# A change to a kernel

A Trainium2 kernel in raw Bass. Each change is traced through the code before it is run; then its result is given, and at the end why.

## The inputs

From the reference program:

~~~python
D_MODEL = 1024
BATCH = 1
SEQ = 512
DEPTH = 2
CHUNK = 64
N_META = 16
N_A_LAYERS = DEPTH // 2
N_B_LAYERS = DEPTH - N_A_LAYERS
CONV_W = 3
HEAD_DIM = 64
N_HEADS = D_MODEL // (2 * HEAD_DIM)
ROT_DIM = HEAD_DIM // 4
ROPE_THETA = 500000.0
Q_BLOCK = 128
N_GROUPS = 4
EXPERTS_PER_GROUP = 8
N_EXPERTS = N_GROUPS * EXPERTS_PER_GROUP
TOP_K = 2
D_EXPERT = 512
ROW_BLOCK = 128
EPS = 1e-6
kernel_name = "yoco_shortconv_diffattn_hiermoe"
_drawn_inputs = setup_inputs
def setup_inputs(seed: int = 0) -> dict:
    key = jax.random.key(seed)
    ks = jax.random.split(key, 24)
    d, f, e = D_MODEL, D_EXPERT, N_EXPERTS
    nrm = lambda k, shp, s: jax.random.normal(k, shp, jnp.float32) * s
    gain = lambda k, shp: 1.0 + 0.02 * jax.random.normal(k, shp, jnp.float32)
    return {
        "x": jax.random.normal(ks[0], (BATCH, SEQ, d), jnp.float32),
        "meta_tokens": nrm(ks[1], (N_META, d), 1.0),
        "a_norm": gain(ks[2], (N_A_LAYERS, d)),
        "a_w_in": nrm(ks[3], (N_A_LAYERS, d, 3 * d), d ** -0.5),
        "a_conv": nrm(ks[4], (N_A_LAYERS, CONV_W, d), CONV_W ** -0.5),
        "a_w_out": nrm(ks[5], (N_A_LAYERS, d, d), d ** -0.5),
        "kv_norm": gain(ks[6], (d,)),
        "w_kv": nrm(ks[7], (d, 2 * d), d ** -0.5),
        "b_norm": gain(ks[8], (N_B_LAYERS, d)),
        "b_w_q": nrm(ks[9], (N_B_LAYERS, d, d), d ** -0.5),
        "b_lambda": nrm(ks[10], (N_B_LAYERS, 4, HEAD_DIM), 0.1),
        "b_subln": gain(ks[11], (N_B_LAYERS, 2 * HEAD_DIM)),
        "b_w_out": nrm(ks[12], (N_B_LAYERS, d, d), d ** -0.5),
        "ffn_norm": gain(ks[13], (DEPTH, d)),
        "r_group": nrm(ks[14], (DEPTH, d, N_GROUPS), d ** -0.5),
        "r_group_b": nrm(ks[15], (DEPTH, N_GROUPS), 0.01),
        "r_expert": nrm(ks[16], (DEPTH, d, e), d ** -0.5),
        "r_expert_b": nrm(ks[17], (DEPTH, e), 0.01),
        "e_gate": nrm(ks[18], (DEPTH, e, d, f), d ** -0.5),
        "e_up": nrm(ks[19], (DEPTH, e, d, f), d ** -0.5),
        "e_down": nrm(ks[20], (DEPTH, e, f, d), f ** -0.5),
        "final_norm": gain(ks[21], (d,)),
    }
def setup_inputs(seed=0):
    import zlib
    import numpy as np
    out = dict(_drawn_inputs(seed))
    spreads = {}
    factors = {'b_norm': 3.684,
     'b_subln': 4.117,
     'r_group_b': 8.0,
     'r_expert_b': 3.019,
     'final_norm': 2.749}
    for name, (base, spread) in spreads.items():
        noise = np.random.default_rng([zlib.crc32(name.encode()), seed]).standard_normal(out[name].shape)
        drawn = base * np.exp(spread * noise) if base else spread * noise
        out[name] = __import__('jax').numpy.asarray(drawn.astype(out[name].dtype))
    for name, factor in factors.items():
        out[name] = (out[name] * factor).astype(out[name].dtype)
    return out
~~~

## The kernel

This version passes the check below. Parts that the changes do not touch are left out, as marked.

~~~python
import math
from contextlib import ExitStack
# ... lines 3 to 8 stand in the diff
ACT = mybir.ActivationFunctionType
AX = mybir.AxisListType.X
P = 128
D = 1024
KC = D // P
SEQ, META = 512, 16
NX = SEQ // P
LEN = SEQ + META
HALF = LEN // 2
W = 512
FE = 512
FC = FE // P
G, EPG = 4, 8
E = G * EPG
HD, NH = 64, 8
# ... lines 24 to 26 left out
C = 64
NBLK = -(-LEN // C)
SPREAD = 1024
EMPTY = 4 * SPREAD
DH = D // 2
MAXMORE = 16
# ... lines 33 to 45 stand in the diff
for _name, _n in (("ident", P), ("upper", P), ("ones", P), ("iota", E), ("iota100", EPG),
                  ("more", (NBLK - 1) * E), ("cos", 5 * ROT), ("sin", 5 * ROT), ("row", 10), ("slot", C), ("half", 1), ("head", 1), ("eps", 1), ("minus_half", NH)):
# ... lines 48 to 50 left out
def rows(t):
    return P if t < NX else META
def cols(t):
    return (META + t * P, META + (t + 1) * P) if t < NX else (0, META)
class Tally:
    def __init__(self, eng, sem):
        self.eng, self.sem, self.n = eng, sem, 0
    def order(self, ins):
        ins.then_inc(self.sem, 1)
        self.n += 1
        self.eng.wait_ge(self.sem, self.n)
def build(nc, x, meta_tokens, a_norm, a_w_in, a_conv, a_w_out, kv_norm, w_kv, b_norm, b_w_q, b_lambda, b_subln,
          b_w_out, ffn_norm, r_group, r_group_b, r_expert, r_expert_b, e_gate, e_up, e_down, final_norm, table, out):
    with ExitStack() as ctx:
        def sb(name, shape, dt=F32):
            return ctx.enter_context(nc.sbuf_tensor(name, shape, dt))
        def sem(name):
            return ctx.enter_context(nc.semaphore(name))
        hn_dram = [nc.dram_tensor(f"hn_rows{l}", [(LEN, SEQ)[l], D], F32).ap() for l in range(2)]
# ... lines 70 to 79 stand in the diff
        gain = sb("gain", [P, 5, KC])
        block_gain = sb("block_gain", [P, 2, KC])
        conv = sb("conv", [P, 3 * KC])
        wr = sb("wr", [P, 2, KC, G + E])
        rbias = sb("rbias", [P, 2, G + E])
# ... lines 85 to 88 left out
        gate = sb("gate", [P, 2, NX + 1])
# ... lines 90 to 99 left out
        actT = act17[:, :].rearrange("p (k n) -> p k n", k=KC)
# ... lines 101 to 110 left out
        before = act17[:, 1024:1216].rearrange("p (c n) -> p c n", n=E)
# ... lines 112 to 118 left out
        kT = arena[:, 0:KC * LEN].rearrange("p (k n) -> p k n", k=KC)
        V = arena[:, KC * LEN:KC * LEN + 5 * D].rearrange("p (t n) -> p t n", n=D)
        third = arena[:, KC * LEN + 5 * D:]
        actT2 = third.rearrange("p (k n) -> p k n", k=KC)
        more_w = arena[:, 0:3 * UNIT].rearrange("p (u n) -> p u n", u=3)
        tail = arena[:, 3 * UNIT:]
        src_more = tail[:, 0:(NBLK - 1) * E].bitcast(U32)
        dst_more = tail[:, 256:256 + (NBLK - 1) * E].bitcast(U32)
        row_of = tail[:, 512:832].rearrange("p (c n) -> p c n", n=E)
# ... lines 128 to 134 stand in the diff
        va = KC * LEN
# ... lines 136 to 141 stand in the diff
        q_pad = h[:, NX, 0:4 * P].rearrange("p (b c n) -> p b c n", b=2, c=2)
        final_gain = knat[:, :, :].rearrange("p b n -> p (b n)")
# ... lines 144 to 152 left out
        ps = ctx.enter_context(nc.psum_tensor("ps", [P, 8, W], F32))
        flat = ps[:, :, :].rearrange("p b n -> p (b n)")
# ... lines 155 to 157 left out
        ring_landed = [sem(f"ring_landed{s}") for s in range(RING)]
        unit_used = sem("unit_used")
# ... lines 160 to 165 stand in the diff
        rstd_ready = sem("rstd_ready")
        turned = [sem(f"turned{n}") for n in range(4)]
        turned_out = [sem(f"turned_out{n}") for n in range(4)]
        in_done, c_copied, u_taken, b_taken = sem("in_done"), sem("c_copied"), sem("u_taken"), sem("b_taken")
# ... lines 170 to 199 left out
        scores_done, max_ready, exp_done = sem("scores_done"), sem("max_ready"), sem("exp_done")
# ... lines 201 to 203 left out
        o_turned, oT_copied = sem("o_turned"), sem("oT_copied")
        final_landed, final_ready = sem("final_landed"), sem("final_ready")
        stored = [sem(f"stored{b}") for b in range(2)]
        block = ctx.enter_context(nc.Block())
# ... lines 208 to 216 stand in the diff
            return META + P * (i + 1)
        def score_view(n):
            i = STEPS[n][0]
# ... lines 220 to 230 stand in the diff
            eng.wait_ge(more_known, layer + 1)
            return eng.value_load(n_more_i[0:1, 0:1], min_val=0, max_val=MAXMORE)
        @block.sync
        def _(sp):
            free_at = {}
            def unit(n, src, **k):
                if n >= RING:
# ... lines 238 to 243 stand in the diff
            for t in range(1, NX):
# ... lines 245 to 247 left out
            for f in range(2):
                for s, part in enumerate((1, 2, 0)):
# ... lines 250 to 256 stand in the diff
                    sp.dma_start(dst.rearrange("p (k n) -> p k n", k=FC), w.rearrange("(f p) n -> p f n", p=P)).then_inc(landing, 16)
                else:
                    sp.dma_start(dst.rearrange("p (a m) -> p a m", a=2),
                                 w.rearrange("(a p c) n -> p a (c n)", a=2, c=KC // 2)).then_inc(landing, 16)
            def experts(layer):
# ... lines 262 to 269 stand in the diff
                                sp.wait_ge(unit_used, q * 6 + (U_MOE[layer] - 6 + 3 * u + done[part]))
                            expert_load(layer, part, bass.ds(q * 2 + u, 1), ring[:, n % RING, :], ring_landed[n % RING])
                            free_at[n % RING] = U_MOE[layer] + 3 * (E - 2 + u) + done[part]
# ... lines 273 to 276 left out
                with sp.If(more > 0):
                    sp.wait_ge(more_steps[layer], MORE_STEPS)
# ... lines 279 to 285 stand in the diff
            wkv = w_kv.rearrange("(p k) n -> p k n", k=KC)
            for f in range(4):
# ... lines 288 to 300 stand in the diff
            for t in range(NX):
# ... lines 302 to 306 left out
        def _(pool):
            def alone():
                pool.sem_inc(passed, 1)
# ... lines 310 to 379 left out
            pool.wait_ge(proj_done, len(JOBS))
            nc.gpsimd.memset(metaT, 0.0).then_inc(pads_clear, 1)
            nc.gpsimd.memset(q_pad, 0.0).then_inc(pads_clear, 1)
            pool.wait_ge(pads_clear, 2)
            pool.wait_ge(rot_copied, len(ROT_JOBS))
            for n, (i, hh) in enumerate(STEPS):
# ... lines 386 to 392 stand in the diff
                    root_heads(n // NH - 1)
            pool.wait_ge(q_padded, 2 * len(STEPS))
            root_heads(NX - 1)
            moe(1)
        @block.scalar
        def _(act):
            step = Tally(act, act_step)
            for i, g in enumerate((ffn_norm[0], kv_norm, ffn_norm[1], b_norm[0])):
                act.dma_start(gain[:, 1 + i, :], g.rearrange("(p k) -> p k", k=KC)).then_inc(param_landed, 16)
# ... lines 402 to 418 left out
            def norm_tile(phase, t):
                r = rows(t)
                if t >= 2:
                    act.wait_ge(turned[phase], t - 1)
                    if phase in (1, 3):
                        act.wait_ge(hn_stored[(phase - 1) // 2][t % 2], 16 * (t // 2))
# ... lines 425 to 442 stand in the diff
                    act.wait_ge(shifted, 2 * layer + k + 1)
                    e_view = (cand[:, 0:tiles_of(layer), 0:G], rv[:, 3, 0:tiles_of(layer)])[k]
                    nc.scalar.activation(e_view, e_view, ACT.Exp).then_inc(exped, 1)
                def pair(q, first):
                    for u in range(2):
                        base = U_MOE[layer] + 3 * u
                        act.wait_ge(unit_used, q * 6 + base + 2)
                        nc.scalar.activation(silu[:, u, :], ps[:, 2 + u, 0:FE // 2], ACT.Silu).then_inc(silu_ready, 1)
                        act.wait_ge(hidden_turned, E * layer + q * 2 + u + 1)
                        nc.scalar.copy(hT[:, u, :], ps[:, 4 + u, 0:FE // 2]).then_inc(hT_ready, 1)
                        act.wait_ge(unit_used, q * 6 + base + 3)
                        if not first:
                            act.wait_ge(scattered[layer][u], q * 16)
                        nc.scalar.copy(y_out[:, u, :], ps[:, 6 + u, :]).then_inc(y_ready, 1)
                pair(0, True)
                with act.Fori(1, PAIRS) as q:
                    pair(q, False)
                more = load_more(act, layer)
                with act.If(more > 0):
                    act.wait_ge(scattered[layer][0], 16 * PAIRS)
                    with act.Fori(0, more) as b:
                        act.wait_ge(more_up[layer], b + 1)
                        nc.scalar.activation(silu[:, 0, :], ps[:, 2, 0:FE // 2], ACT.Silu).then_inc(more_silu[layer], 1)
                        act.wait_ge(more_h_turned[layer], b + 1)
                        nc.scalar.copy(hT[:, 0, :], ps[:, 4, 0:FE // 2]).then_inc(more_hT[layer], 1)
                        act.wait_ge(more_down[layer], b + 2)
# ... lines 469 to 477 stand in the diff
            for p, (kind, f, t) in enumerate(JOBS):
                r = rows(t)
                act.wait_ge(proj_done, p + 1)
                if kind == "v":
                    if f == 0 and t == NX:
                        act.wait_ge(v_cleared, 1)
                    dst = V[0:r, t, f * W:(f + 1) * W]
                else:
                    n = ROT_JOBS.index(p)
                    if n >= 2:
# ... lines 488 to 493 stand in the diff
                if n >= 2:
# ... lines 495 to 497 left out
                nc.scalar.copy(probT[n % 2][:, 0:(i + 1) * P], flat[:, 4 * W:4 * W + (i + 1) * P]).then_inc(aT_copied, 1)
                nc.scalar.copy(metaT[0:META, n % 2, :], flat[0:META, 5 * W:5 * W + P]).then_inc(aT_copied, 1)
            def copy_o(i):
# ... lines 501 to 503 left out
                nc.scalar.copy(nat[:, i % 2, :], flat[:, 6 * W:8 * W]).then_inc(o_copied, 1)
# ... lines 505 to 510 left out
            for n, (i, hh) in enumerate(STEPS):
# ... lines 512 to 516 left out
                for c in range(2):
                    act.wait_ge(max_ready, 2 * n + c + 1)
                    nc.scalar.activation(prob[:, n % 3, c, 0:keys(i)], s[:, c, :], ACT.Exp, bias=small[:, 4 + 2 * (n % 2) + c:5 + 2 * (n % 2) + c],
# ... lines 520 to 528 stand in the diff
                if t >= 2:
                    act.wait_ge(stored[t % 2], 16 * (t // 2))
                root_mean_square(4, t)
# ... lines 532 to 585 stand in the diff
                pe.wait_ge(turned_out[1 + 2 * layer], t + 1)
                a = cols(t)[0]
                for k in range(KC):
                    last = mm(ps[0:r, 2, t * (G + E):(t + 1) * (G + E)], actT[:, k, a:a + r], wr[:, layer, k, :],
                              start=(k == 0), stop=(k == KC - 1))
                last.then_inc(logits_done, 1)
            def gate_up(b, pair_w):
                for k in range(KC):
                    a, c = divmod(k, KC // 2)
                    x = xT[:, b, (2 * c + a) * C:(2 * c + a + 1) * C]
                    for f in range(2):
                        w = pair_w[:, :, k * FE + f * FE // 2:k * FE + (f + 1) * FE // 2]
                        last = mm(ps[f * C:(f + 1) * C, 2 + b, :].rearrange("p (g n) -> p g n", g=2), x, w, start=(k == 0), stop=(k == KC - 1))
# ... lines 599 to 604 left out
            def turn_hidden(b):
                pe.sem_inc(passed, 1)
                for c in range(2):
                    last = nc.tensor.transpose(ps[:, 4 + b, c * P:(c + 1) * P], hidden[:, b, c * P:(c + 1) * P], ident)
                return last
            def down(b, w):
                for f in range(FC):
                    a, c = divmod(f, 2)
                    for o in range(2):
                        last = mm(ps[o * C:(o + 1) * C, 6 + b, :], hT[:, b, (2 * c + a) * C:(2 * c + a + 1) * C],
                                  w[:, f * D + o * DH:f * D + (o + 1) * DH], start=(f == 0), stop=(f == FC - 1))
                return last
            def table_rows(column, nt):
                for n in range(2 * nt):
                    for f in range(2):
# ... lines 620 to 640 stand in the diff
                span = (nt + 1) * E
                mm(ps[:, 3, 0:span], cst("upper"), member[:, 0:nt + 1, :].rearrange("p t e -> p (t e)"), start=True, stop=False)
                mm(ps[:, 3, 0:span], cst("ones"), before[:, 0:nt + 1, :].rearrange("p t e -> p (t e)"), start=False, stop=True
# ... lines 644 to 646 left out
                def pair(q, first, last_pair):
                    for u in range(2):
                        (gs, gv), (us, uv), (ds, dv) = (expert_unit(layer, q, u, part) for part in ("gate", "up", "down"))
                        pe.wait_ge(ring_landed[gs], gv)
                        pe.wait_ge(ring_landed[us], uv)
# ... lines 652 to 670 left out
                with pe.If(more > 0):
# ... lines 672 to 676 left out
                    with pe.Fori(0, more) as b:
# ... lines 678 to 683 left out
                        turn_hidden(0).then_inc(more_h_turned[layer], 1)
# ... lines 685 to 709 stand in the diff
                pe.wait_ge(roped, n + 1)
                if n >= 2:
                    pe.wait_ge(rot_copied, n - 1)
# ... lines 713 to 725 stand in the diff
            while nrot < len(ROT_JOBS):
                turn_rot(nrot)
                nrot += 1
            def scores(n):
                i, hh = STEPS[n]
# ... lines 731 to 750 left out
            def weigh(n):
# ... lines 752 to 757 left out
                for j in range(i + 1):
                    last = mm(o, probT[n % 2][:, j * P:(j + 1) * P], V[:, j, hh * P:(hh + 1) * P], start=False, stop=(j == i))
                last.then_inc(av_done, 1)
            def turn_o(i):
                pe.wait_ge(o_ready, i + 1)
                for k in range(KC):
                    last = nc.tensor.transpose(flat[:, 4 * W + k * P:4 * W + (k + 1) * P], nat[:, i % 2, k * P:(k + 1) * P], ident)
                last.then_inc(o_turned, 1)
            pe.wait_ge(rot_copied, len(ROT_JOBS))
            pe.wait_ge(proj_copied, len(JOBS))
            last_n = len(STEPS) - 1
# ... lines 769 to 774 stand in the diff
                    pe.wait_ge(oT_copied, n // NH)
                if 2 <= n <= last_n + 2:
                    turn_a(n - 2)
                if n >= 3:
                    weigh(n - 3)
# ... lines 780 to 786 stand in the diff
            step = Tally(dve, dve_step)
            order = step.order
            def rstd_tile(phase, t):
                r = rows(t)
                dve.wait_ge(squared, 5 * phase + t + 1)
                v.reciprocal(rstd[0:r, t:t + 1], ssq[0:r, t:t + 1]).then_inc(rstd_ready, 1)
            def gained(dst, t, g):
# ... lines 794 to 804 stand in the diff
            lp = stage_lam.rearrange("p (a b d) -> p a b d", a=2, b=2)
            order(v.tensor_tensor(lp[:, :, 0, :], lp[:, :, 0, :], lp[:, :, 1, :], ALU.mult))
            v.tensor_reduce(lam[:, 0:2], lp[:, :, 0, :], AX, ALU.add).then_inc(lam_ready, 1)
# ... lines 808 to 828 stand in the diff
                order(v.tensor_reduce(top, vals, AX, ALU.max))
                order(v.tensor_tensor(tmp, vals, bcast(top, width, 2), ALU.is_equal))
                order(v.scalar_tensor_tensor(tmp, tmp, -100.0, bcast(cst("iota100")[:, 0:width], n, 1), ALU.mult, ALU.add))
                order(v.tensor_reduce(index, tmp, AX, ALU.min))
                order(v.tensor_tensor(onehot, iota, bcast(index, width, 2), ALU.is_equal))
            def moe(layer):
                nt = tiles_of(layer)
                ph = 1 + 2 * layer
                def add_tile(t):
                    r, b = rows(t), 4 + 2 * (t % 2)
                    dve.wait_ge(out_done, (NX + 1) * layer + t + 1)
                    v.tensor_tensor(h[0:r, t, :], h[0:r, t, :], flat[0:r, b * W:(b + 2) * W], ALU.add).then_inc(mixed, 1)
                def norm_rest(t):
                    rstd_tile(ph, t)
# ... lines 843 to 848 stand in the diff
                lg = ps[:, 2, 0:nt * (G + E)].rearrange("p (t n) -> p t n", t=nt)
# ... lines 850 to 940 left out
                with dve.If(more > 0):
# ... lines 942 to 968 left out
                    with dve.Fori(0, more) as b:
# ... lines 970 to 972 left out
                        v.tensor_tensor(hidden[:, 0, :], silu[:, 0, :], ps[:, 2, FE // 2:], ALU.mult).then_inc(more_hidden[layer], 1)
                dve.nop()
            def combine(layer, t):
                r = rows(t)
                dve.wait_ge(y_landed[layer][t], 32)
                order(v.scalar_tensor_tensor(h[0:r, t, :], y_in(t, 0), gate[0:r, 0, t:t + 1], h[0:r, t, :], ALU.mult, ALU.add))
# ... lines 979 to 991 stand in the diff
                r = rows(t)
                dve.wait_ge(proj_copied, p + 1)
                if n:
                    dve.wait_ge(roped, n)
                X = knat[0:r, n % 2, :].rearrange("p (g d) -> p g d", d=HD)[:, :, 0:ROT]
                A = rope[0:r, 0:8 * ROT].rearrange("p (g d) -> p g d", g=8)
                B = rope[0:r, 8 * ROT:16 * ROT].rearrange("p (g d) -> p g d", g=8)
                cc = bcast(cst("cos", r)[:, t * ROT:(t + 1) * ROT], 8, 1)
                ss = bcast(cst("sin", r)[:, t * ROT:(t + 1) * ROT], 8, 1)
                hr = ROT // 2
                order(v.tensor_tensor(A, X, cc, ALU.mult))
                order(v.tensor_tensor(B[:, :, 0:hr], X[:, :, hr:], ss[:, :, 0:hr], ALU.mult))
                order(v.tensor_tensor(B[:, :, hr:], X[:, :, 0:hr], ss[:, :, hr:], ALU.mult))
                v.tensor_tensor(X, A, B, ALU.add).then_inc(roped, 1)
            def take_rot(n):
# ... lines 1007 to 1019 stand in the diff
            order(v.tensor_scalar(lam[:, 5:6], lam[:, 4:5], -LAM_INIT, None, ALU.add))
            def maxima(n):
                i = STEPS[n][0]
                s = score_view(n)
                for c0, c1 in ((0, 2),) if i < NX - 1 else ((0, 1), (1, 2)):
                    dve.wait_ge(scores_done, 2 * n + c1)
# ... lines 1026 to 1050 left out
            def take_o(i):
                dve.wait_ge(o_turned, i + 1)
                v.tensor_scalar(actT[:, :, i * P:(i + 1) * P], flat[:, 4 * W:6 * W].rearrange("p (k n) -> p k n", k=KC), subln[:, :], None,
                                ALU.mult).then_inc(oT_copied, 1)
            for n in range(len(STEPS)):
                maxima(n)
                if n >= 1:
                    difference(n - 1)
                if n >= NH and n % NH == 4:
                    mean_heads(n // NH - 1)
                if n >= NH and n % NH == 5:
# ... lines 1062 to 1071 stand in the diff
                combine(1, t)
# ... lines 1073 to 1124 left out
~~~

## The check

Each version is built for the chip and then run in the instruction-level simulator with its race detector on. The run must end, and the outputs must be finite and agree with the reference within bounds. A version can fail by a data race, a semaphore race, a deadlock, NaN or inf, wrong values, a read of memory that it has not written, or a refusal by the build. The simulator fills memory that was never written with NaN and refuses most reads of bytes that still belong to an earlier tile.

## Change 1, to the kernel above

~~~diff
--- before.py
+++ after.py
@@ -3,6 +3,7 @@
 import concourse.bass as bass
 from concourse import mybir
 F32 = mybir.dt.float32
+F32R = mybir.dt.float32r
 U32 = mybir.dt.uint32
 I32 = mybir.dt.int32
 ALU = mybir.AluOpType
@@ -33,13 +34,20 @@
 MORE_STEPS = 2 * MAXMORE + 4
 RING = 6
 UNIT = KC * W
-U_IN, U_AOUT, U_MOE0 = 0, 6, 8
-U_KV = U_MOE0 + 3 * E
-U_Q = U_KV + 4
-U_BOUT = U_Q + 2
-U_MOE1 = U_BOUT + 2
+U_IN, U_AOUT = 0, 6
+U_MOE0 = U_AOUT + 4
+U_KVQ = U_MOE0 + 3 * E
+U_QT = U_KVQ + 12
+U_BOUT = U_QT + 1
+U_MOE1 = U_BOUT + 4
 U_MOE = (U_MOE0, U_MOE1)
-ORDER = (("down", "gate", "up"), ("gate", "up", "down"))
+ORDER = ("gate", "up", "down")
+assert all((U_MOE[l] + 3 * u) % RING < RING - 1 for l in range(2) for u in range(2))
+QUARTERS = 4
+S_IN, S_AOUT = 0, 3 * KC
+S_KVQ = S_AOUT + 2 * QUARTERS
+S_BOUT = S_KVQ + 6 * QUARTERS
+T_OUT, T_KVQ, T_BOUT = NX + 1, 2 * (NX + 1), 3 * (NX + 1)
 PAIRS = E // 2
 CONST = {}
 _at = 0
@@ -70,10 +78,14 @@
         y_dram = [nc.dram_tensor(f"expert_rows{l}", [2 * SPREAD, D], F32).ap() for l in range(2)]
         hn_halves = [a.rearrange("r (a n) -> (r a) n", a=2) for a in hn_dram]
         y_halves = [a.rearrange("r (a n) -> (r a) n", a=2) for a in y_dram]
+        with ExitStack() as names:
+            parts = [names.enter_context(nc.sbuf_tensor(f"parts{i}", [P, n], F32R))
+                     for i, n in enumerate([UNIT] * RING + [KC * LEN, KC * LEN, (NX + 1) * D, KC * LEN])]
+        ring_parts, (act17_parts, front_parts, middle_parts, third_parts) = parts[:RING], parts[RING:]
         ring = sb("ring", [P, RING, UNIT])
-        h = sb("h", [P, NX + 1, D])
         act17 = sb("act17", [P, KC * LEN])
         arena = sb("arena", [P, 2 * KC * LEN + (NX + 1) * D])
+        h = sb("h", [P, NX + 1, D])
         nat = sb("nat", [P, 2, D])
         knat = sb("knat", [P, 2, W])
         const = sb("const", [P, NCONST])
@@ -128,7 +140,7 @@
         rank_of = tail[:, 832:842]
         rank_b = tail[:, 842:852]
         tab_more = act17[:, 0:3 * 256].rearrange("p (c n) -> p c n", c=3)
-        stage = arena[:, 0:1600]
+        stage = knat[:, :, :].rearrange("p b n -> p (b n)")
         stage_r = stage[:, 0:2 * KC * (G + E)].rearrange("p (l n) -> p l n", l=2)
         stage_lam = stage[:, 576:832]
         stage_conv = stage[0:3 * KC, 832:960]
@@ -136,6 +148,12 @@
         c_gate = arena[:, va:va + 2 * LEN].rearrange("p (b n) -> p b n", b=2)
         cu = arena[:, va + 2 * LEN:va + 3 * LEN + 2]
         z = arena[:, va + 3 * LEN + 2:va + 4 * LEN + 2]
+        chunks = lambda ap: ap.rearrange("p (k n) -> p k n", k=KC)
+        act17_low = chunks(act17_parts[:, :])
+        front_high = chunks(front_parts[:, :])
+        third_part = chunks(third_parts[:, :])
+        w_high = middle_parts[:, 4 * LEN + 2:4 * LEN + 2 + 2 * UNIT // 4].rearrange("p (b k n) -> p b k n", b=2, k=KC)
+        qT = chunks(ring[:, U_QT % RING, :])
         prob = third[:, 0:6 * LEN].rearrange("p (b c n) -> p b c n", b=3, c=2)
         probT = (h[:, NX, 4 * P:8 * P], third[:, 6 * LEN:6 * LEN + 4 * P])
         metaT = third[:, 6 * LEN + 4 * P:6 * LEN + 6 * P].rearrange("p (b n) -> p b n", b=2)
@@ -160,6 +178,8 @@
         passed = sem("passed")
         dve_step, act_step = sem("dve_step"), sem("act_step")
         params_ready, conv_turned, conv_ready = sem("params_ready"), sem("conv_turned"), sem("conv_ready")
+        w_high_ready, w_low_ready = sem("w_high_ready"), sem("w_low_ready")
+        act_high_ready, act_low_ready = sem("act_high_ready"), sem("act_low_ready")
         lam_ready, lam_exp = sem("lam_ready"), sem("lam_exp")
         squared = sem("squared")
         scaled = sem("scaled")
@@ -208,9 +228,17 @@
         N_PARAM = 17
         def tiles_of(layer):
             return NX + 1 if layer == 0 else NX
+        A_OUT_AT = {KC - 3: (0,), KC - 2: (1,), KC - 1: (2, 3)}
+        SPLIT_ORDER = [0, 1]
+        for j in range(KC):
+            SPLIT_ORDER += [i for i in range(3 * j + 2, 3 * j + 5) if i < S_AOUT] + [S_AOUT + q for q in A_OUT_AT.get(j, ())]
+        SPLIT_ORDER += list(range(S_AOUT + QUARTERS, S_BOUT + 2 * QUARTERS))
+        SPLITS = {i: n + 1 for n, i in enumerate(SPLIT_ORDER)}
+        B_OUT_AT = {16 + i: S_BOUT + i for i in range(2 * QUARTERS)}
         JOBS = ([("k", f, t) for f in range(2) for t in range(NX + 1)]
                 + [("v", f, t) for f in range(2) for t in range(NX + 1)]
                 + [("q", f, t) for f in range(2) for t in range(NX)])
+        SPLIT_AFTER = {5 * u + q: S_KVQ + (u + 1) * QUARTERS + q for u in range(5) for q in range(QUARTERS)}
         ROT_JOBS = [p for p, j in enumerate(JOBS) if j[0] != "v"]
         STEPS = [(i, hh) for i in range(NX) for hh in range(NH)]
         def keys(i):
@@ -220,11 +248,35 @@
             if i < NX - 1:
                 return ps[:, 2 * (n % 2):2 * (n % 2) + 2, 0:keys(i)]
             return flat[:, 0:4 * W].rearrange("p (c n) -> p c n", c=2)[:, :, 0:keys(i)]
+        MADE = {m + 1 for m in range(U_AOUT, U_MOE0, 2)} | {m + 1 for m in range(U_KVQ, U_QT, 2)} | {m + 1 for m in range(U_BOUT, U_MOE1, 2)} | {U_QT}
+        def landing(n):
+            return 16 * sum(m not in MADE for m in range(n % RING, n + 1, RING))
         def landed(eng, n):
-            eng.wait_ge(ring_landed[n % RING], 16 * (n // RING + 1))
+            eng.wait_ge(ring_landed[n % RING], landing(n))
+        def weight_piece(i):
+            if i < S_AOUT:
+                j, s = divmod(i, 3)
+                n = U_IN + 3 * (j // 4) + s
+                at = lambda ap: chunks(ap)[:, :, (j % 4) * P:(j % 4 + 1) * P]
+                return at(ring[:, n % RING, :]), at(ring_parts[n % RING][:, :]), w_high[:, i % 2], n, None
+            base, first = (U_AOUT, S_AOUT) if i < S_KVQ else (U_KVQ, S_KVQ) if i < S_BOUT else (U_BOUT, S_BOUT)
+            f, q = divmod(i - first, QUARTERS)
+            n = base + 2 * f
+            a, b = q * UNIT // QUARTERS, (q + 1) * UNIT // QUARTERS
+            return ring[:, n % RING, a:b], ring_parts[n % RING][:, a:b], ring_parts[(n + 1) % RING][:, a:b], n, n + 1
+        def act_tile(i):
+            group, t = divmod(i, NX + 1)
+            a, b = cols(t)
+            if group == 3:
+                a, b = t * P, (t + 1) * P
+            src = (actT, actT2, flat[:, 0:KC * P].rearrange("p (k n) -> p k n", k=KC), actT)[group]
+            src = src[:, :, 0:rows(t)] if group == 2 else src[:, :, a:b]
+            high = (front_high, front_high, third_part, front_high)[group][:, :, a:b]
+            low = (act17_low, third_part, act17_low, act17_low)[group][:, :, a:b]
+            return src, high, low
         def expert_unit(layer, q, u, part):
-            n = U_MOE[layer] + 3 * u + ORDER[layer].index(part)
-            return n % RING, 16 * (n // RING + 1) + 16 * q
+            n = U_MOE[layer] + 3 * u + ORDER.index(part)
+            return n % RING, landing(n) + 16 * q
         def bcast(ap, n, at):
             return ap.unsqueeze(at).to_broadcast([*ap.shape[:at], n, *ap.shape[at:]])
         def load_more(eng, layer):
@@ -238,6 +290,9 @@
                     sp.wait_ge(unit_used, free_at[n % RING])
                 free_at[n % RING] = n + 1
                 sp.dma_start(ring[:, n % RING, :].rearrange("p (k n) -> p k n", **k), src).then_inc(ring_landed[n % RING], 16)
+            def split_unit(n, src):
+                unit(n, src, k=KC)
+                free_at[(n + 1) % RING] = n + 2
             sp.dma_start(h[:, 0, :], x[0, 0:P, :]).then_inc(x_landed[0], 16)
             sp.dma_start(const[:, :], table).then_inc(const_landed, 16)
             sp.dma_start(gain[:, 0, :], a_norm[0].rearrange("(p k) -> p k", k=KC)).then_inc(const_landed, 16)
@@ -250,7 +305,7 @@
                     unit(U_IN + 3 * f + s, w_in[:, :, part * D + f * W:part * D + (f + 1) * W], k=KC)
             w_o = a_w_out[0].rearrange("(k p) n -> p k n", p=P)
             for f in range(2):
-                unit(U_AOUT + f, w_o[:, :, f * W:(f + 1) * W], k=KC)
+                split_unit(U_AOUT + 2 * f, w_o[:, :, f * W:(f + 1) * W])
             def expert_load(layer, part, ex, dst, landing):
                 w = {"gate": e_gate, "up": e_up, "down": e_down}[part][layer, ex].rearrange("o a b -> (o a) b")
                 if part == "down":
@@ -262,8 +317,8 @@
                 done = {"gate": 2, "up": 2, "down": 3}
                 def pair(q, first):
                     for u in range(2):
-                        for part in ORDER[layer] if first else ("gate", "up", "down"):
-                            n = U_MOE[layer] + 3 * u + ORDER[layer].index(part)
+                        for j, part in enumerate(ORDER):
+                            n = U_MOE[layer] + 3 * u + j
                             if first:
                                 sp.wait_ge(unit_used, free_at[n % RING])
                             else:
@@ -279,7 +334,7 @@
                     with sp.Fori(0, more) as b:
                         ex = sp.value_load(more_i[0:1, 1, bass.ds(b, 1)], min_val=0, max_val=E - 1)
                         sp.wait_ge(more_down[layer], b + 1)
-                        for j, part in enumerate(ORDER[1]):
+                        for j, part in enumerate(ORDER):
                             expert_load(layer, part, bass.ds(ex, 1), more_w[:, j, :], more_w_landed[layer])
                 sp.nop()
             experts(0)
@@ -288,13 +343,14 @@
                 if f == 1:
                     for t in range(NX + 1):
                         sp.wait_ge(y_landed[0][t], 32)
-                unit(U_KV + f, wkv[:, :, f * W:(f + 1) * W], k=KC)
+                split_unit(U_KVQ + 2 * f, wkv[:, :, f * W:(f + 1) * W])
             wq = b_w_q[0].rearrange("(p k) n -> p k n", k=KC)
             for f in range(2):
-                unit(U_Q + f, wq[:, :, f * W:(f + 1) * W], k=KC)
+                split_unit(U_KVQ + 8 + 2 * f, wq[:, :, f * W:(f + 1) * W])
+            free_at[U_QT % RING] = U_QT + 1
             wo = b_w_out[0].rearrange("(k p) n -> p k n", p=P)
             for f in range(2):
-                unit(U_BOUT + f, wo[:, :, f * W:(f + 1) * W], k=KC)
+                split_unit(U_BOUT + 2 * f, wo[:, :, f * W:(f + 1) * W])
             experts(1)
             sp.wait_ge(o_ready, NX)
             sp.dma_start(final_gain, final_norm.partition_broadcast(P)).then_inc(final_landed, 16)
@@ -386,7 +442,7 @@
                 if n >= 2:
                     pool.wait_ge(scores_done, 2 * (n - 1))
                 for c in range(2):
-                    nc.gpsimd.tensor_copy(q_pad[c * HD:(c + 1) * HD, n % 2, c, :], actT[c * HD:(c + 1) * HD, hh, i * P:(i + 1) * P]
+                    nc.gpsimd.tensor_copy(q_pad[c * HD:(c + 1) * HD, n % 2, c, :], qT[c * HD:(c + 1) * HD, hh, i * P:(i + 1) * P]
                                           ).then_inc(q_padded, 1)
                 if n >= NH and n % NH == 5:
                     pool.wait_ge(q_padded, 2 * n + 2)
@@ -425,18 +481,62 @@
                 root_mean_square(phase, t)
                 act.wait_ge(rstd_ready, 5 * phase + t + 1)
                 nc.scalar.activation(nat[0:r, t % 2, :], h[0:r, t, :], ACT.Copy, scale=rstd[0:r, t:t + 1]).then_inc(scaled, 1)
+            def weight_high(i):
+                src, _, high, n, n_high = weight_piece(i)
+                landed(act, n)
+                if n_high is None:
+                    if i >= 2:
+                        act.wait_ge(in_done, i - 1)
+                elif n_high >= RING:
+                    act.wait_ge(unit_used, n_high - RING + 1)
+                if S_KVQ <= i < S_BOUT:
+                    f, q = divmod(i - S_KVQ, QUARTERS)
+                    for k in range(2):
+                        part = src[:, k * W:(k + 1) * W]
+                        nc.scalar.activation(part, part, ACT.Copy, scale=gain[:, 2 if f < 4 else 4, 2 * q + k:2 * q + k + 1]).then_inc(act_step, 1)
+                    step.n += 2
+                    act.wait_ge(act_step, step.n)
+                nc.scalar.copy(high, src).then_inc(w_high_ready, 1)
+            def act_high(i):
+                group, t = divmod(i, NX + 1)
+                if group == 0:
+                    act.wait_ge(turned_out[0], t + 1)
+                elif group == 1:
+                    act.wait_ge(b_taken, KC)
+                elif group == 2:
+                    act.wait_ge(turned[2], t + 1)
+                else:
+                    act.wait_ge(oT_copied, t + 1)
+                src, high, _ = act_tile(i)
+                nc.scalar.copy(high, src).then_inc(act_high_ready, 1)
             act.wait_ge(const_landed, 32)
             for t in range(NX + 1):
                 act.wait_ge(x_landed[t], 16)
                 norm_tile(0, t)
+                if t >= 1:
+                    act_high(t - 1)
+            act_high(NX)
+            weight_high(0)
+            weight_high(1)
             for j in range(KC):
+                weight_high(3 * j + 2)
                 act.wait_ge(in_done, 3 * j + 1)
                 if j >= 2:
                     act.wait_ge(u_taken, j - 1)
                 g = 2 * ((3 * j) % 4)
                 nc.scalar.copy(c_gate[:, j % 2, :].rearrange("p (a n) -> p a n", a=2), ps[:, g:g + 2, 0:HALF]).then_inc(c_copied, 1)
+                for i in (3 * j + 3, 3 * j + 4):
+                    if i < S_AOUT:
+                        weight_high(i)
+                for q in A_OUT_AT.get(j, ()):
+                    weight_high(S_AOUT + q)
+            act_high(T_OUT)
+            for q in range(QUARTERS):
+                weight_high(S_AOUT + QUARTERS + q)
             def moe(layer):
                 for t in range(tiles_of(layer)):
+                    if t + 1 < tiles_of(layer):
+                        act_high((T_OUT, T_BOUT)[layer] + t + 1)
                     act.wait_ge(mixed, (NX + 1) * layer + t + 1)
                     norm_tile(1 + 2 * layer, t)
                 for k in range(2):
@@ -469,9 +569,12 @@
                         nc.scalar.copy(y_out[:, 0, :], ps[:, 6, :]).then_inc(more_y[layer], 1)
                 act.nop()
             moe(0)
+            for q in range(QUARTERS):
+                weight_high(S_KVQ + q)
             for t in range(NX + 1):
                 act.wait_ge(combined[0], t + 1)
                 norm_tile(2, t)
+                act_high(T_KVQ + t)
                 if t == 0:
                     act.wait_ge(lam_ready, 1)
                     nc.scalar.activation(lam[:, 2:4], lam[:, 0:2], ACT.Exp).then_inc(lam_exp, 1)
@@ -488,6 +591,8 @@
                         act.wait_ge(rot_turned, n - 1)
                     dst = knat[0:r, n % 2, :]
                 nc.scalar.copy(dst, ps[0:r, 4 + p % 4, :]).then_inc(proj_copied, 1)
+                if p in SPLIT_AFTER:
+                    weight_high(SPLIT_AFTER[p])
             def copy_aT(n):
                 i = STEPS[n][0]
                 act.wait_ge(a_turned, n + 1)
@@ -520,9 +625,13 @@
                                          scale=HD ** -0.5, accum_out=small[:, 48 + 2 * (n % 3) + c:49 + 2 * (n % 3) + c]).then_inc(exp_done, 1)
                 if n >= 2:
                     copy_aT(n - 2)
+                if n in B_OUT_AT:
+                    weight_high(B_OUT_AT[n])
             for n in range(len(STEPS) - 2, len(STEPS)):
                 copy_aT(n)
             copy_o(NX - 1)
+            act.wait_ge(scores_done, 2 * len(STEPS))
+            act_high(T_BOUT)
             moe(1)
             for t in range(NX):
                 act.wait_ge(combined[1], t + 1)
@@ -532,54 +641,61 @@
         @block.tensor
         def _(pe):
             mm = nc.tensor.matmul
-            def turn(phase, t, free):
+            def turn(phase, t):
                 r = rows(t)
                 pe.wait_ge(scaled, 5 * phase + t + 1)
                 if t >= 1:
-                    pe.wait_ge(turned_out[phase], free(t))
+                    if phase == 2:
+                        pe.wait_ge(act_low_ready, T_KVQ + t)
+                    else:
+                        pe.wait_ge(turned_out[phase], t)
                 for k in range(KC):
                     last = nc.tensor.transpose(flat[:, k * P:k * P + r], nat[0:r, t % 2, k:D:KC], ident[0:r, 0:r])
                 last.then_inc(turned[phase], 1)
             pe.wait_ge(const_landed, 32)
             for t in range(NX + 1):
-                turn(0, t, lambda t: t)
+                turn(0, t)
             pe.wait_ge(param_landed, 16 * N_PARAM)
             nc.tensor.transpose(ps[:, 2, 0:3 * KC], stage_conv, ident[0:3 * KC, 0:3 * KC]).then_inc(conv_turned, 1)
-            pe.wait_ge(turned_out[0], NX + 1)
+            pe.wait_ge(act_low_ready, NX + 1)
             pe.wait_ge(conv_ready, 1)
             for j in range(KC):
                 for s in range(3):
                     g = 3 * j + s
                     n = U_IN + 3 * (j // 4) + s
-                    if j % 4 == 0:
-                        landed(pe, n)
+                    pe.wait_ge(w_low_ready, SPLITS[g])
                     if g >= 4:
                         jj, ss = divmod(g - 4, 3)
                         pe.wait_ge((c_copied, u_taken, b_taken)[ss], jj + 1)
                     b = 2 * (g % 4)
-                    w = ring[:, n % RING, :].rearrange("p (k n) -> p k n", k=KC)
+                    _, low, high, _, _ = weight_piece(g)
                     for k in range(KC):
-                        for a in range(2):
-                            last = mm(ps[:, b + a, 0:HALF], w[:, k, (j % 4) * P:(j % 4 + 1) * P], actT[:, k, a * HALF:(a + 1) * HALF],
-                                      start=(k == 0), stop=(k == KC - 1))
+                        for i, (w, acts) in enumerate(((high, front_high), (high, act17_low), (low, front_high))):
+                            for a in range(2):
+                                last = mm(ps[:, b + a, 0:HALF], w[:, k, :], acts[:, k, a * HALF:(a + 1) * HALF],
+                                          start=(k == 0 and i == 0), stop=(k == KC - 1 and i == 2))
                     last.then_inc(in_done, 1)
                     if j % 4 == 3:
                         pe.wait_ge(in_done, g + 1)
                         pe.sem_inc(unit_used, 1)
-            def out_proj(layer, t, src, col0):
+            def product(bank, high, low, n, first_piece):
+                w_low, w_high = (chunks(ring_parts[m % RING][:, :]) for m in (n, n + 1))
+                for k in range(KC):
+                    if first_piece is not None and k % 2 == 0:
+                        pe.wait_ge(w_low_ready, SPLITS[first_piece + k // 2])
+                    for i, (x, w) in enumerate(((high, w_high), (high, w_low), (low, w_high))):
+                        last = mm(bank, x[:, k, :], w[:, k, :], start=(k == 0 and i == 0), stop=(k == KC - 1 and i == 2))
+                return last
+            def out_proj(layer, t):
                 r, n = rows(t), (U_AOUT, U_BOUT)[layer]
-                if t == 0:
-                    if layer == 0:
-                        pe.wait_ge(b_taken, KC)
-                    landed(pe, n)
-                    landed(pe, n + 1)
+                tile = (T_OUT, T_BOUT)[layer] + t
+                pe.wait_ge(act_low_ready, tile + 1)
                 if t >= 2:
                     pe.wait_ge(mixed, (NX + 1) * layer + t - 1)
                 b = 4 + 2 * (t % 2)
+                _, high, low = act_tile(tile)
                 for f in range(2):
-                    w = ring[:, (n + f) % RING, :].rearrange("p (k n) -> p k n", k=KC)
-                    for k in range(KC):
-                        last = mm(ps[0:r, b + f, :], src[:, k, col0:col0 + r], w[:, k, :], start=(k == 0), stop=(k == KC - 1))
+                    last = product(ps[0:r, b + f, :], high, low, n + 2 * f, (S_AOUT, S_BOUT)[layer] + f * QUARTERS if t == 0 else None)
                 last.then_inc(out_done, 1)
             def logits(layer, t):
                 r = rows(t)
@@ -620,21 +736,21 @@
                         last = mm(ps[f * C:(f + 1) * C, 2, column:column + E], at_slot[:, n, :], row_of[:, n, :],
                                   start=(n == 0), stop=(n == 2 * nt - 1))
                 return last
-            def moe(layer, src, col):
+            def moe(layer):
                 nt = tiles_of(layer)
                 ph = 1 + 2 * layer
                 for t in range(nt):
-                    out_proj(layer, t, src, col(t))
+                    out_proj(layer, t)
                     if t == nt - 1:
                         pe.wait_ge(out_done, (NX + 1) * layer + nt)
-                        pe.sem_inc(unit_used, 2)
+                        pe.sem_inc(unit_used, 4)
                     if t == 0:
                         pe.wait_ge(params_ready, 4)
                     if t >= 1:
-                        turn(ph, t - 1, lambda t: t)
+                        turn(ph, t - 1)
                     if t >= 2:
                         logits(layer, t - 2)
-                turn(ph, nt - 1, lambda t: t)
+                turn(ph, nt - 1)
                 logits(layer, nt - 2)
                 logits(layer, nt - 1)
                 pe.wait_ge(members, layer + 1)
@@ -685,25 +801,21 @@
                         pe.wait_ge(more_hT[layer], b + 1)
                         down(0, more_w[:, 2, :]).then_inc(more_down[layer], 1)
                 pe.nop()
-            moe(0, actT2, lambda t: cols(t)[0])
+            moe(0)
             def project(p):
                 kind, f, t = JOBS[p]
                 r = rows(t)
-                n = {"k": U_KV, "v": U_KV + 2, "q": U_Q}[kind] + f
-                src, a = (actT2, t * P) if kind == "q" else (actT, cols(t)[0])
-                if t == 0:
-                    landed(pe, n)
+                u = p // 5 if kind != "q" else 4 + f
                 if p >= 4:
                     pe.wait_ge(proj_copied, p - 3)
-                if kind == "k" and f == 0:
-                    pe.wait_ge(turned_out[2], min(2 * t + 2, 2 * NX + 1))
-                w = ring[:, n % RING, :].rearrange("p (k n) -> p k n", k=KC)
-                for k in range(KC):
-                    last = mm(ps[0:r, 4 + p % 4, :], src[:, k, a:a + r], w[:, k, :], start=(k == 0), stop=(k == KC - 1))
+                if p <= NX:
+                    pe.wait_ge(act_low_ready, T_KVQ + t + 1)
+                _, high, low = act_tile(T_KVQ + t)
+                last = product(ps[0:r, 4 + p % 4, :], high, low, U_KVQ + 2 * u, S_KVQ + u * QUARTERS if t == 0 else None)
                 last.then_inc(proj_done, 1)
                 if t == (NX - 1 if kind == "q" else NX):
                     pe.wait_ge(proj_done, p + 1)
-                    pe.sem_inc(unit_used, 1)
+                    pe.sem_inc(unit_used, 2)
             def turn_rot(n):
                 _, f, t = JOBS[ROT_JOBS[n]]
                 r = rows(t)
@@ -713,13 +825,13 @@
                 for c in range(4):
                     last = nc.tensor.transpose(ps[:, 2 + n % 2, c * P:c * P + r], knat[0:r, n % 2, c * P:(c + 1) * P], ident[0:r, 0:r])
                 last.then_inc(rot_turned, 1)
-            turn(2, 0, None)
-            turn(2, 1, lambda t: 2 * t)
+            turn(2, 0)
+            turn(2, 1)
             nrot = 0
             for p in range(len(JOBS)):
                 project(p)
                 if p + 2 <= NX:
-                    turn(2, p + 2, lambda t: 2 * t)
+                    turn(2, p + 2)
                 while p >= NX - 1 and nrot < len(ROT_JOBS) and ROT_JOBS[nrot] <= p - 1:
                     turn_rot(nrot)
                     nrot += 1
@@ -769,6 +881,8 @@
             for n in range(len(STEPS) + 3):
                 if n <= last_n:
                     scores(n)
+                if n == last_n:
+                    pe.sem_inc(unit_used, 1)
                 if NH <= n <= last_n and n % NH == 7:
                     pe.wait_ge(aT_copied, 2 * (n - 2))
                     turn_o(n // NH - 1)
@@ -780,7 +894,7 @@
             turn_o(NX - 1)
             pe.wait_ge(oT_copied, NX)
             pe.wait_ge(o_copied, NX)
-            moe(1, actT, lambda t: t * P)
+            moe(1)
         @block.vector
         def _(dve):
             v = nc.vector
@@ -794,11 +908,22 @@
                 r = rows(t)
                 return v.tensor_tensor(dst, flat[:, 0:KC * P].rearrange("p (k n) -> p k n", k=KC)[:, :, 0:r],
                                        bcast(gain[:, g, :], r, 2), ALU.mult)
+            def weight_low(i):
+                src, low, high, _, _ = weight_piece(i)
+                dve.wait_ge(w_high_ready, SPLITS[i])
+                v.tensor_tensor(low, src, high, ALU.subtract).then_inc(w_low_ready, 1)
+            def act_low(i):
+                src, high, low = act_tile(i)
+                dve.wait_ge(act_high_ready, i + 1)
+                return v.tensor_tensor(low, src, high, ALU.subtract).then_inc(act_low_ready, 1)
             dve.wait_ge(const_landed, 32)
             for t in range(NX + 1):
                 rstd_tile(0, t)
                 dve.wait_ge(turned[0], t + 1)
                 gained(actT[:, :, cols(t)[0]:cols(t)[1]], t, 0).then_inc(turned_out[0], 1)
+                if t >= 1:
+                    act_low(t - 1)
+            act_low(NX)
             dve.wait_ge(conv_turned, 1)
             v.tensor_copy(conv[:, :], ps[:, 2, 0:3 * KC]).then_inc(conv_ready, 1)
             dve.wait_ge(param_landed, 16 * N_PARAM)
@@ -808,21 +933,33 @@
             order(v.tensor_scalar(subln[:, :], subln[:, :], 1.0 - LAM_INIT, None, ALU.mult))
             order(v.memset(cu[:, 0:2], 0.0))
             dve.wait_ge(conv_ready, 1)
+            weight_low(0)
+            weight_low(1)
             halves = lambda ap: ap.rearrange("p (a n) -> p a n", a=2)
             for j in range(KC):
                 g = 3 * j + 1
                 b = 2 * (g % 4)
+                weight_low(3 * j + 2)
                 dve.wait_ge(c_copied, j + 1)
                 dve.wait_ge(in_done, g + 1)
                 v.tensor_tensor(halves(cu[:, 2:]), halves(c_gate[:, j % 2, :]), ps[:, b:b + 2, 0:HALF], ALU.mult).then_inc(u_taken, 1)
+                if 3 * j + 3 < S_AOUT:
+                    weight_low(3 * j + 3)
                 dve.wait_ge(u_taken, j + 1)
                 order(v.tensor_scalar(z, cu[:, 0:LEN], conv[:, j:j + 1], None, ALU.mult))
                 for k in (1, 2):
                     order(v.scalar_tensor_tensor(z, cu[:, k:k + LEN], conv[:, k * KC + j:k * KC + j + 1], z, ALU.mult, ALU.add))
+                if 3 * j + 4 < S_AOUT:
+                    weight_low(3 * j + 4)
+                for q in A_OUT_AT.get(j, ()):
+                    weight_low(S_AOUT + q)
                 b = 2 * ((g + 1) % 4)
                 dve.wait_ge(in_done, g + 2)
                 v.tensor_tensor(halves(actT2[:, j, :]), halves(z), ps[:, b:b + 2, 0:HALF], ALU.mult).then_inc(b_taken, 1)
                 dve.wait_ge(b_taken, j + 1)
+            act_low(T_OUT)
+            for q in range(QUARTERS):
+                weight_low(S_AOUT + QUARTERS + q)
             def first_max(vals, n, width, top, index, onehot):
                 tmp = work[:, 0:n, 0:width]
                 iota = bcast(cst("iota")[:, 0:width], n, 1)
@@ -843,6 +980,8 @@
                     dve.wait_ge(turned[ph], t + 1)
                     gained(actT[:, :, cols(t)[0]:cols(t)[1]], t, ph).then_inc(turned_out[ph], 1)
                 for t in range(nt):
+                    if t + 1 < nt:
+                        act_low((T_OUT, T_BOUT)[layer] + t + 1)
                     add_tile(t)
                     norm_rest(t)
                 dve.wait_ge(logits_done, (NX + 1) * layer + nt)
@@ -979,13 +1118,12 @@
                 v.scalar_tensor_tensor(h[0:r, t, :], y_in(t, 1), gate[0:r, 1, t:t + 1], h[0:r, t, :], ALU.mult, ALU.add
                                        ).then_inc(combined[layer], 1)
             moe(0)
+            for q in range(QUARTERS):
+                weight_low(S_KVQ + q)
             for t in range(NX + 1):
                 combine(0, t)
                 rstd_tile(2, t)
-                dve.wait_ge(turned[2], t + 1)
-                gained(actT[:, :, cols(t)[0]:cols(t)[1]], t, 2).then_inc(turned_out[2], 1)
-                if t < NX:
-                    gained(actT2[:, :, t * P:(t + 1) * P], t, 4).then_inc(turned_out[2], 1)
+                act_low(T_KVQ + t)
             def rotate(n):
                 p = ROT_JOBS[n]
                 _, f, t = JOBS[p]
@@ -1007,13 +1145,17 @@
                 kind, f, t = JOBS[ROT_JOBS[n]]
                 r = rows(t)
                 dve.wait_ge(rot_turned, n + 1)
-                dst, a = (kT, cols(t)[0]) if kind == "k" else (actT, t * P)
+                dst, a = (kT, cols(t)[0]) if kind == "k" else (qT, t * P)
                 src = ps[:, 2 + n % 2, :].rearrange("p (c n) -> p c n", c=4)[:, :, 0:r]
                 v.tensor_copy(dst[:, 4 * f:4 * f + 4, a:a + r], src).then_inc(rot_copied, 1)
-            for n in range(len(ROT_JOBS)):
-                rotate(n)
-                if n >= 1:
-                    take_rot(n - 1)
+            for p in range(len(JOBS)):
+                if p in ROT_JOBS:
+                    n = ROT_JOBS.index(p)
+                    rotate(n)
+                    if n >= 1:
+                        take_rot(n - 1)
+                if p in SPLIT_AFTER:
+                    weight_low(SPLIT_AFTER[p])
             take_rot(len(ROT_JOBS) - 1)
             dve.wait_ge(lam_exp, 1)
             order(v.tensor_tensor(lam[:, 4:5], lam[:, 3:4], lam[:, 2:3], ALU.subtract))
@@ -1062,10 +1204,13 @@
                     norm_heads(n // NH - 1)
                 if n >= NH and n % NH == 7:
                     take_o(n // NH - 1)
+                if n in B_OUT_AT:
+                    weight_low(B_OUT_AT[n])
             difference(len(STEPS) - 1)
             mean_heads(NX - 1)
             norm_heads(NX - 1)
             take_o(NX - 1)
+            act_low(T_BOUT)
             moe(1)
             dve.wait_ge(final_landed, 16)
             for t in range(NX):
~~~

### Trace

1. Hunks in order.
- Constants: `F32R`; `U_MOE0 = 10`, `U_KVQ = 106`, `U_QT = 118`, `U_BOUT = 119`, `U_MOE1 = 123`; one `ORDER`; piece numbers 0, 24, 32, 56.
- Allocation: F32R aliases of ring, `act17` and arena; `h` moved; `stage` moved into `knat`; views `front_high`, `act17_low`, `third_part`, `w_high`, `qT`.
- Four new semaphores; the `SPLIT_ORDER` tables; `landing`, `weight_piece`, `act_tile`, `expert_unit`.
- SP: `split_unit` reserves two slots, loads one.
- Pool: `q_pad` is filled from `qT`.
- ACT: `weight_high`, `act_high`, and their calls.
- PE: three products per contraction chunk; waits on `w_low_ready` and `act_low_ready`; `unit_used` steps of 4, 2 and 1.
- DVE: `weight_low`, `act_low`; `gained` removed from phase 2; a loop over all `JOBS`.

2. Do the aliases cover the same bytes? The part sizes are 6 x 4096, 4224, 4224, 5120, 4224 floats. `ring` is 6 x 4096, `act17` 4224, and `arena` 2 x 4224 + 5120 = 13568 in the order front, middle, third. The real tensors follow directly, after the alias stack closes, and `h` has moved behind them. Row sizes of 16384, 16896 and 20480 bytes are all multiples of 512, so padding does not shift them. No extra space remains held. `stage` needs 960 floats and `knat` has 1024.

3. Does `w_high` meet the convolution buffers? `z` ends at middle offset 4*528+2 = 2114. `w_high` covers 2114 to 4162, below 5120. They are disjoint.

4. Piece counts. ACT issues 0, 1, then per j pieces 3j+2, 3j+3, 3j+4 and the A-out pieces, which is `SPLIT_ORDER`. Then come 28..31, 32..35, 36..55 after jobs 0-3, 5-8, 10-13, 15-18, 20-23, then 56..63 at steps 16..23. DVE makes the same sequence. Activation tiles run 0-4, 5-9, 10-14, 15-18 on both engines, so `i + 1` is the exact count.

5. First loop. For j=0, `weight_high(2)` waits `in_done` 1, whose matmuls need only `weight_low(0)`. DVE reaches `weight_low(2)`, then `c_copied` 1, which needs the same `in_done` 1. `weight_low(3)` needs `in_done` 2, supplied by piece 1. `weight_low(4)` needs `in_done` 3, supplied by piece 2, already split. A middle trip, j=4: piece 14 waits `in_done` 13, g=12, whose guard is g-4=8, `b_taken` 3; that is past. At j=7 only 23 and then A-out pieces 2, 3 remain. Reuse of `w_high[i % 2]` waits until piece i-2 was multiplied. No cycle appears.

6. A-out slots: unit 6 is in slot 0 and its high half in slot 1. ACT waits `unit_used` 7-6+1 = 2, that is units 0 and 1 released, which happens at j=3. Unit 8 uses slots 2, 3 and waits 4, released at g=21; its ACT calls come after `act_high(T_OUT)`, which waits `b_taken` 8. This same wait protects `front_high` from the last input matmul.

7. Expert slots. Layer 0: gate, up, down are 10, 11, 12 in slots 4, 5, 0 and 13, 14, 15 in 1, 2, 3, adjacent as `pair_w` needs. Layer 1: 3, 4, 5 and 0, 1, 2. `landing` skips made units: slot 1 omits unit 7, so unit 13 waits 16*2, matching loads 1 and 13. Slot 3 omits 9. `unit_used` after A-out is 6+4 = 10, the base expected at `U_MOE[0]`.

8. KV/Q slots. Unit 106/107 is in 4/5, 108/109 in 0/1, 110/111 in 2/3, 112/113 in 4/5, 114/115 in 0/1, 116/117 in 2/3. Unit 112 waits 107, met at 108 after job 4. Unit 114 waits 109, met at 110 after job 9. For 109 ACT waits 104, although the gate of that slot is released at 105; does this expose the slot? ACT's last expert trip already waited 15*6+13+3 = 106, so it is covered.

9. Phase 2 PSUM. PE turns tile t into banks 0-1; ACT copies high, DVE subtracts from the same banks after `act_high_ready`, and PE waits `act_low_ready` at 10+t, precisely tile t-1. The two readers are ordered, so the collision warning of the Trainium skill's PSUM page is respected. `v.tensor_tensor` has one PSUM input, which that page allows. The last turn comes after project(2), before project(4) needs ACT's copies, so ACT is not stuck.

10. Projection loop. At p=3 PE can turn rotary jobs 0..2; DVE then passes `take_rot(2)` and `weight_low(39)`, in time for project(5). Project(10) needs piece 43, at DVE p=8, after turn 7, issued at PE p=8. V jobs need no rotation. Project(24) needs piece 55 at DVE p=23 after `take_rot(12)`; job 22 is turned after project(23). No wait closes a loop.

11. Weight gains: each quarter holds two k rows of 512, and `gain[..., 2*q+k]` is their gain in the `(p k)` layout; row 2 is `kv_norm`, row 4 `b_norm`. The in-place ACT scaling is followed by `act.wait_ge(act_step, step.n)` before the copy reads it. Gain data landed long before, through DVE's parameter wait and `mixed`.

12. `qT` is slot 4, 8 x 512 floats, exactly a unit. Its previous tenant 112 ends at job 19; the first q write follows `rot_turned` 11, after job 21. Pool waits for all rotary copies. PE adds 1 after the last scores, making 119, the value unit 124 in slot 4 waits for. The q_padded wait within `scores` is in left-out lines. B-out is 119/120 in slots 5/0 and 121/122 in 1/2; ACT waits 115 and 117, met by 116 and 118. Four more give 123 = `U_MOE1`.

13. Layer 1 columns: does `gained(t)`, writing 16+128t to 144+128t, destroy tile t+1's low part? PE issues `out_proj(t+1)` before `turn(t)`, and DVE waits for that turn. PE matmuls complete in program order, as the TensorE page states. `act_low(t+1)` precedes `gained(t)` in DVE. Conversely no later `act_low` touches earlier logits columns. `front_high` overwrites kT only after `scores_done` 64.

14. Same-engine reads: `act_low` after `gained` or `take_o` passes through ACT's semaphore in both cases. Removed `turned_out[2]` increments have their printed waiters removed too. The place of `y_in` is left out. The old code reloaded ring slots without waiting for combines, and `third` was already written tile by tile there.

15. Numerics: high*high + high*low + low*high drops only the low*low term; the start flag is on the first product and stop on the last. PE operands are all written under F32R names by ACT or DVE. The Trainium skill does not give the rounding of float32r.

16. Weighing: no printed line gives a race, cycle or wrong count. The riskiest new access is the in-place low part of `act17` beside `gained` in layer 1, closed by `turn(ph, t - 1)` after `out_proj(layer, t)`. The remaining doubt lies in the aliases and the left-out buffers. The forecast is a pass.

Verdict before the run: it passes the check (chance of passing: 77 in 100).

### Result

The version passed the check.

## Why change 1 passed

A near version deadlocked:

~~~text
DeadlockException: Deadlock detected!
simulate(): machine quiescent with 16 timeline(s) still parked — deadlock:
  core 0 I-1694: parked on SemWait { wait: SyncWait { sync_type: semaphore, id: 230, ant_name: Some("a_turned"), wait_mode: sem_ge_imm, wait_value: Some(22), wait_reg: None }, receive_overhead_ns: 4 }
  core 0 I-194: parked on SemWait { wait: SyncWait { sync_type: semaphore, id: 113, ant_name: Some("unit_used"), wait_mode: sem_ge_imm, wait_value: Some(119), wait_reg: None }, receive_overhead_ns: 0 }
[cut]
~~~

From that version to this one:

~~~diff
--- before.py
+++ after.py
@@ -1199,6 +1199,4 @@
                 if n >= 1:
                     difference(n - 1)
-                if n in B_OUT_AT:
-                    weight_low(B_OUT_AT[n])
                 if n >= NH and n % NH == 4:
                     mean_heads(n // NH - 1)
@@ -1207,4 +1205,6 @@
                 if n >= NH and n % NH == 7:
                     take_o(n // NH - 1)
+                if n in B_OUT_AT:
+                    weight_low(B_OUT_AT[n])
             difference(len(STEPS) - 1)
             mean_heads(NX - 1)
~~~

The tightest place is the last B-out piece in the attention loop. `B_OUT_AT` puts piece 63 at n = 23, where `take_o(1)` is also due.

On PE, n = 23 runs `turn_o(1)`, then `pe.wait_ge(oT_copied, n // NH)`, needing 2, and only then `turn_a(21)`. ACT runs `copy_aT(21)`, which waits for `a_turned` 22, before `weight_high(63)`. DVE supplies the second `oT_copied` in `take_o(1)`. In this version `take_o(n // NH - 1)` stands before `weight_low(B_OUT_AT[n])`, so PE is freed, ACT copies and splits, and DVE then finds `w_high_ready`.

The near version put `weight_low` right after `difference(n - 1)`. DVE then waited for `weight_high(63)`, ACT for `turn_a(21)`, PE for `take_o(1)`: a cycle. The message's `a_turned` wait at 22 is ACT's, since `copy_aT` waits for n + 1. The `unit_used` wait at 119 is likely SP's for slot 4, a consequence: PE adds that increment only at `last_n`. The DVE and PE waits are in the cut part of the message. The rule comes from the code: each engine meets its waits in program order. A chip run of either version is not run.

The trace in hindsight. The forecast was right, but the trace did not close the deciding risk. Step 4 listed "56..63 at steps 16..23" and left the attention loop there. No step set `weight_low(63)` against `take_o(1)`, `turn_a(21)` and `copy_aT(21)`, the one cycle a two-line move creates. Step 16 named `act17` beside `gained` as the riskiest access, which the near run does not touch.

The pass settles step 15's doubt about float32r only as far as the simulator's bounds go, and steps 2 and 14 likewise for the aliases and `y_in`. Step 12 rested on left-out lines for the wait on `q_padded`.

To carry over. When a two-engine split is inserted into a pipelined loop, trace the trip where it shares a step with another handshake. Check that the waiting engine has already issued what its partner needs to reach its half.
